# A change to a kernel

A Trainium2 kernel in raw Bass. Each change is traced through the code before it is run; then its result is given, and at the end why.

## The inputs

From the reference program:

~~~python
D_MODEL = 1024
BATCH = 1
SEQ = 256
DEPTH = 2
D_MIX = D_MODEL
POOL_WIDTH = D_MIX // 4
POOL_WINDOWS = (2, 4, 8, 16)
POOL_GROUP = POOL_WIDTH // len(POOL_WINDOWS)
QK_NOPE = 128
QK_ROPE = 64
V_HEAD = 128
ATTN_WIDTH = D_MIX - POOL_WIDTH
N_HEADS = ATTN_WIDTH // V_HEAD
Q_LORA = 384
KV_LORA = 256
IN_WIDTH = POOL_WIDTH + Q_LORA + KV_LORA + QK_ROPE
ROPE_THETA = 10000.0
Q_BLOCK = 128
N_EXPERTS = 64
TOP_K = 8
N_GROUPS = 8
TOPK_GROUPS = 4
D_EXPERT = D_MODEL // 4
ROUTED_SCALE = 2.5
DISPATCH_BLOCK = 256
DEEPNORM_ALPHA = (2.0 * DEPTH) ** 0.25
DEEPNORM_BETA = (8.0 * DEPTH) ** -0.25
LN_EPS = 1e-5
RMS_EPS = 1e-6
kernel_name = "hybrid_pool_mla_moe_deepnorm_adaln"
_drawn_inputs = setup_inputs
def setup_inputs(seed: int = 0) -> dict:
    key = jax.random.key(seed)
    ks = jax.random.split(key, 26)
    L, D, E, F = DEPTH, D_MODEL, N_EXPERTS, D_EXPERT
    def nrm(k, shape, scale):
        return jax.random.normal(k, shape, jnp.float32) * scale
    return {
        "x": nrm(ks[0], (BATCH, SEQ, D), 1.0),
        "c": nrm(ks[1], (BATCH, D), 1.0),
        "positions": (jnp.arange(SEQ, dtype=jnp.int32)[None, :]
                      + jax.random.randint(ks[2], (BATCH, 1), 0, 4096, dtype=jnp.int32)),
        "w_ada": nrm(ks[3], (L, D, 6 * D), D ** -0.5),
        "b_ada": nrm(ks[4], (L, 6 * D), 0.01),
        "w_in": nrm(ks[5], (L, D, IN_WIDTH), D ** -0.5),
        "q_norm_g": 1.0 + nrm(ks[6], (L, Q_LORA), 0.01),
        "kv_norm_g": 1.0 + nrm(ks[7], (L, KV_LORA), 0.01),
        "w_uq": nrm(ks[8], (L, Q_LORA, N_HEADS * (QK_NOPE + QK_ROPE)), Q_LORA ** -0.5),
        "w_ukv": nrm(ks[9], (L, KV_LORA, N_HEADS * (QK_NOPE + V_HEAD)), KV_LORA ** -0.5),
        "w_pool": nrm(ks[10], (L, len(POOL_WINDOWS), POOL_GROUP, POOL_GROUP), POOL_GROUP ** -0.5),
        "pool_scale": 1.0 + nrm(ks[11], (L, POOL_WIDTH), 0.1),
        "w_out": nrm(ks[12], (L, D_MIX, D), DEEPNORM_BETA * D_MIX ** -0.5),
        "ln1_g": 1.0 + nrm(ks[13], (L, D), 0.01),
        "ln1_b": nrm(ks[14], (L, D), 0.01),
        "w_router": nrm(ks[15], (L, D, E), D ** -0.5),
        "router_bias": nrm(ks[16], (L, E), 0.01),
        "w_exp_gate": nrm(ks[17], (L, E, D, F), D ** -0.5),
        "w_exp_up": nrm(ks[18], (L, E, D, F), D ** -0.5),
        "w_exp_down": nrm(ks[19], (L, E, F, D), DEEPNORM_BETA * F ** -0.5),
        "w_sh_gate": nrm(ks[20], (L, D, F), D ** -0.5),
        "w_sh_up": nrm(ks[21], (L, D, F), D ** -0.5),
        "w_sh_down": nrm(ks[22], (L, F, D), DEEPNORM_BETA * F ** -0.5),
        "ln2_g": 1.0 + nrm(ks[23], (L, D), 0.01),
        "ln2_b": nrm(ks[24], (L, D), 0.01),
    }
def setup_inputs(seed=0):
    import zlib
    import numpy as np
    out = dict(_drawn_inputs(seed))
    spreads = {}
    factors = {'q_norm_g': 7.072, 'kv_norm_g': 4.11}
    for name, (base, spread) in spreads.items():
        noise = np.random.default_rng([zlib.crc32(name.encode()), seed]).standard_normal(out[name].shape)
        drawn = base * np.exp(spread * noise) if base else spread * noise
        out[name] = __import__('jax').numpy.asarray(drawn.astype(out[name].dtype))
    for name, factor in factors.items():
        out[name] = (out[name] * factor).astype(out[name].dtype)
    return out
~~~

## The kernel

This version passes the check below. Parts that the changes do not touch are left out, as marked.

~~~python
from contextlib import ExitStack
import numpy as np
import concourse.bass as bass
# ... lines 4 to 9 stand in the diff
AX_X = mybir.AxisListType.X
NT = 2
T = NT * P
D = 1024
KT = D // P
L = 2
# ... lines 16 to 19 left out
H = 6
# ... lines 21 to 23 left out
E, NG, TOPG, TOPK = 64, 8, 4, 8
F = 256
FT = F // P
UNIT = 64
RING = 4
ALPHA = (2.0 * L) ** 0.25
LN_EPS, RMS_EPS = 1e-5, 1e-6
ROUTED = 2.5
SCALE = float(QW) ** -0.5
# ... lines 33 to 54 stand in the diff
    c[:, C_ID:C_ID + P] = np.eye(P)
    causal = np.where(i[:, None] >= i[None, :], 0.0, NEG)
    c[:, C_MASK:C_MASK + P] = causal
    c[:, C_MASK + 2 * P:C_MASK + 3 * P] = causal
    c[:, C_UP:C_UP + P] = i[:, None] < i[None, :]
    c[:, C_ONE:C_ONE + P] = 1.0
# ... lines 61 to 67 stand in the diff
        inside = (t[:, None] <= t[None, :]) & (t[:, None] > t[None, :] - w)
        band[k] = inside / np.minimum(t + 1, w)[None, :] - np.eye(T)
    first = band[:, :P, :].transpose(1, 0, 2).reshape(P, -1)
    second = band[:, P:, P:].transpose(1, 0, 2).reshape(P, -1)
    return c, np.ascontiguousarray(np.concatenate([first, second], axis=1).astype(np.float32))
def decoder_trunk(nc, x, c, positions, w_ada, b_ada, w_in, q_norm_g, kv_norm_g, w_uq, w_ukv, w_pool,
                  pool_scale, w_out, ln1_g, ln1_b, w_router, router_bias, w_exp_gate, w_exp_up,
                  w_exp_down, w_sh_gate, w_sh_up, w_sh_down, ln2_g, ln2_b, consts_dram, band_dram, out):
    mod_dram = nc.dram_tensor("mod_rows", (L, 6 * D), F32, kind="Internal").ap()
    ds = bass.ds
    with ExitStack() as ctx:
        ctx.enter_context(nc.allow_non_contiguous_dma(reason="short vectors laid on partitions"))
        def sb(name, cols, dt=F32, rows=P):
            return ctx.enter_context(nc.sbuf_tensor(name, [rows, cols], dt))
        def sem(name):
# ... lines 83 to 89 stand in the diff
        rows = sb("rows", 5 * D)
        temp = sb("temp", 2 * D)
        const = sb("const", C_N)
        modl = sb("modl", 2 * KT)
        c32 = sb("c32", KT * 32)
# ... lines 95 to 100 stand in the diff
        g_row, lng_row, lnb_row, sc_row, sh_row = (rows[:, i * D:(i + 1) * D] for i in range(5))
# ... lines 102 to 108 stand in the diff
        upper = const[:, C_UP:C_UP + P]
        ones = const[:, C_ONE:C_ONE + P]
        freq = const[:, C_FREQ:C_FREQ + HALF]
        def gate_w(s):
            return ring[:, s * SLOT_W:s * SLOT_W + KT * F].rearrange("p (k f) -> p k f", k=KT)
        def up_w(s):
            return ring[:, s * SLOT_W + KT * F:s * SLOT_W + 2 * KT * F].rearrange("p (k f) -> p k f", k=KT)
        def down_w(s):
            return ring[:, s * SLOT_W + 2 * KT * F:(s + 1) * SLOT_W].rearrange("p (k d) -> p k d", k=FT)
        def gate_up(s):
            return ring[:, s * SLOT_W:s * SLOT_W + 2 * KT * F].rearrange("p (q k f) -> p q k f", q=2, k=KT)
        ada = [ring[:, s * ADA_W:(s + 1) * ADA_W].rearrange("p (g n) -> p g n", g=4) for s in range(ADA_BUFS)]
# ... lines 121 to 133 left out
        latT3 = carve(5 * T).rearrange("p (k t) -> p k t", k=5)
        band_sb = carve(len(WINDOWS) * (T + P))
        band0 = band_sb[:, 0:len(WINDOWS) * T].rearrange("p (g t) -> p g t", t=T)
        band1 = band_sb[:, len(WINDOWS) * T:].rearrange("p (g t) -> p g t", t=P)
        tmT3 = carve(2 * T).rearrange("p (g t) -> p g t", g=2)
        wpool3 = carve(2 * 64).rearrange("p (g d) -> p g d", g=2)
        assert at[0] <= RING * SLOT_W
# ... lines 141 to 145 left out
        sP = temp[:, 0:768].rearrange("p (b n) -> p b n", b=2)
        PT = temp[:, 768:1536].rearrange("p (b n) -> p b n", b=2)
        junk = temp[:, 1536:1536 + QL]
        mt = [0]
        def moe(n):
            mt[0] += n
# ... lines 152 to 172 stand in the diff
        score = rt(0).rearrange("p (j e) -> p j e", j=NT)
        choice = rt(128).rearrange("p (j e) -> p j e", j=NT)
        top2 = rt(256)
        gs = rt(384, NT * NG).rearrange("p (j g) -> p j g", j=NT)
        grank = rt(400, NT * NG).rearrange("p (j g) -> p j g", j=NT)
        cmp1 = rt(512).rearrange("p (j a b) -> p j a b", j=NT, a=NG)
        cmp2 = rt(640).rearrange("p (j a b) -> p j a b", j=NT, a=NG)
        masked = rt(768).rearrange("p (j e) -> p j e", j=NT)
        top8 = rt(896, NT * 8).rearrange("p (j e) -> p j e", j=NT)
        gsum = rt(912, NT)
        grec = rt(914, NT)
        kcnt = temp[0:1, 1024:1024 + E]
# ... lines 185 to 190 stand in the diff
        eps_rms = small[:, 5:6]
        bn = small[:, 16:40].rearrange("p (j s) -> p j s", j=NT)
        mv = small[:, 40:44].rearrange("p (j s) -> p j s", j=NT)
        std = small[:, 44:46]
        rstd = small[:, 46:48]
        nmr = small[:, 48:50]
# ... lines 197 to 203 left out
        cs = sb("cs", NT * ROPE)
# ... lines 205 to 210 left out
        ps = ctx.enter_context(nc.psum_tensor("ps", [P, 8, 512], F32))
        acc3 = ps[:, 0:4, :].rearrange("p (j h) n -> p j h n", j=NT)
        B_F, B_T, B_0, B_1 = 4, 5, 6, 7
        names = """consts_in x_in c_in pos_in eps_set cT_done c32_ready bias_in ada_done mod_val_ready
        modT_done modl_ready mod_written
        rope_ready layer_ready xT_done xT_ready win_in proj_done projA_ready projD_ready ssq_ready std_ready
        lat_ready krp_ready band_in tm_done tm_ready lat_done latT_ready krT_done krT_ready vec_in wpool_in pool_done
        pool_ready w2_in jobs_done jobsA_ready jobsD_ready qr_ready qrT_done qrT_ready scores_done s_ready
# ... lines 219 to 226 stand in the diff
        ada_used = [sem(f"ada_used{i}") for i in range(ADA_BUFS)]
        w_landed = [sem(f"w_landed{i}") for i in range(RING)]
        w_free = [sem(f"w_free{i}") for i in range(RING)]
        def passed(eng):
            eng.sem_inc(s["waits_passed"], 1)
# ... lines 232 to 237 stand in the diff
                eng.sem_inc(s[n], B0)
            for n in twice.split():
                eng.sem_inc(s[n], 2 * B0)
            for one in ones:
                eng.sem_inc(one, 1)
        @block.sync
        def _(sp):
            sp.dma_start(c8, c.rearrange("b (k p) -> (b k) p", p=P)).then_inc(s["c_in"], 16)
            sp.dma_start(const[:, :], consts_dram).then_inc(s["consts_in"], 16)
            sp.dma_start(posi, positions.rearrange("b (j p) -> p (b j)", p=P)).then_inc(s["pos_in"], 16)
            sp.dma_start(x3, x.rearrange("b (j p) d -> p (b j) d", p=P)).then_inc(s["x_in"], 16)
            def ada_tiles(l, first, end):
                for t in range(first, end):
                    part, kt = divmod(t, KT)
                    sp.wait_ge(ada_used[t % ADA_BUFS], l * ADA_USES + t // ADA_BUFS + 1)
                    src = w_ada[ds(l, 1), kt * P:(kt + 1) * P, part * ADA_W:(part + 1) * ADA_W]
                    sp.dma_start(ada[t % ADA_BUFS], src.rearrange("a p (g n) -> p (a g) n", g=4)).then_inc(ada_landed[t % ADA_BUFS], 16)
            def ada_bias(l, part):
                src = b_ada[ds(l, 1), part * ADA_W:(part + 1) * ADA_W]
                for g in range(4):
                    sp.dma_start(mod_bias[part][32 * g:32 * g + 32, :],
                                 src[:, g * 512:(g + 1) * 512].to_broadcast([32, 512])).then_inc(s["bias_in"], 16)
            def store_mod(l, part):
                sp.wait_ge(s["mod_val_ready"], l * 3 + part + 1)
                dst = mod_dram[ds(l, 1), part * ADA_W:(part + 1) * ADA_W].rearrange("a (g n) -> (a g) n", g=4)
                sp.dma_start(dst, mod_val[part][0:P:32, :]).then_inc(s["mod_written"], 16)
                sp.wait_ge(s["mod_written"], (l * 2 + part) * 16)
            def lay(w, l):
                return w[ds(l, 1)]
            def expert(slot, l, e):
                sp.dma_start(gate_w(slot), w_exp_gate[ds(l, 1), ds(e, 1)].rearrange("a b (p k) f -> p (a b k) f", k=KT)).then_inc(w_landed[slot], 16)
                sp.dma_start(up_w(slot), w_exp_up[ds(l, 1), ds(e, 1)].rearrange("a b (p k) f -> p (a b k) f", k=KT)).then_inc(w_landed[slot], 16)
                sp.dma_start(down_w(slot), w_exp_down[ds(l, 1), ds(e, 1)].rearrange("a b (k p) d -> p (a b k) d", p=P)).then_inc(w_landed[slot], 16)
            def row(dst, src, sm_):
                sp.dma_start(dst, src.to_broadcast([P, D])).then_inc(sm_, 16)
            with sp.Fori(0, L) as l:
                def mod_row(dst, m, sm_):
                    row(dst, mod_dram[ds(l, 1), m * D:(m + 1) * D], sm_)
                sp.wait_ge(s["sh_free"], l + 1)
                ada_bias(l, 0)
                for k in range(2):
                    sp.wait_ge(w_free[k], l * (E // RING) + 1)
# ... lines 280 to 291 left out
                for g in range(2):
                    sp.dma_start(wpool3[:, g, :], w_pool[ds(l, 1), 2 * g:2 * g + 2].rearrange("a g c d -> (a g c) d")).then_inc(s["wpool_in"], 16)
                sp.dma_start(uq3, lay(w_uq, l).rearrange("a (k p) n -> p (a k) n", p=P)).then_inc(s["w2_in"], 16)
                sp.dma_start(ukv3, lay(w_ukv, l).rearrange("a (k p) n -> p (a k) n", p=P)).then_inc(s["w2_in"], 16)
# ... lines 296 to 300 left out
                row(lnb_row, lay(ln1_b, l), s["rows1_in"])
                ada_tiles(l, 16, 20)
                store_mod(l, 1)
                mod_row(g_row, 2, s["rows1_in"])
                ada_tiles(l, 20, 24)
# ... lines 306 to 311 stand in the diff
                sp.dma_start(gate_w(3), lay(w_sh_gate, l).rearrange("a (p k) f -> p (a k) f", k=KT)).then_inc(s["sh_landed"], 16)
                sp.dma_start(up_w(3), lay(w_sh_up, l).rearrange("a (p k) f -> p (a k) f", k=KT)).then_inc(s["sh_landed"], 16)
                sp.dma_start(down_w(3), lay(w_sh_down, l).rearrange("a (k p) d -> p (a k) d", p=P)).then_inc(s["sh_landed"], 16)
                expert(2, l, 2)
                sp.wait_ge(s["h2_ready"], (l + 1) * NT)
                sp.dma_start(rbias, lay(router_bias, l).to_broadcast([P, E])).then_inc(s["rbias_in"], 16)
                mod_row(g_row, 5, s["rows2_in"])
                row(lng_row, lay(ln2_g, l), s["rows2_in"])
# ... lines 320 to 329 stand in the diff
        @block.tensor
        def _(pe):
            mm = nc.tensor.matmul
            tr = nc.tensor.transpose
            start_counts(pe, "gu_done midT_done ST_done scat_done", "gath_done down_done",
                         [s["mix_done"], s["sh_free"], *ada_used])
            pe.wait_ge(s["consts_in"], 16)
            pe.wait_ge(s["c_in"], 16)
            tr(ps[:, 4, 0:KT], c8, ident[0:KT, 0:KT]).then_inc(s["cT_done"], 1)
            pe.wait_ge(s["c32_ready"], 1)
            def modulation(l, part):
                for kt in range(KT):
                    t = part * KT + kt
                    pe.wait_ge(ada_landed[t % ADA_BUFS], (l * ADA_USES + t // ADA_BUFS + 1) * 16)
                    passed(pe)
                    for g in range(4):
                        last = mm(ps[32 * g:32 * g + 32, 7, :], c32v[:, kt, :], ada[t % ADA_BUFS][:, g, :],
                                  start=kt == 0, stop=kt == KT - 1)
                    last.then_inc(ada_used[t % ADA_BUFS], 1)
            with pe.Fori(0, L) as l:
# ... lines 350 to 410 left out
                for j in range(NT):
# ... lines 412 to 415 left out
                    last.then_inc(s["jobs_done"], 1)
                n = 2
                for hp in range(H // 2):
# ... lines 419 to 424 left out
                    last.then_inc(s["jobs_done"], 1)
                    n += 1
                for hp in range(H // 2):
# ... lines 428 to 433 left out
                    last.then_inc(s["jobs_done"], 1)
                    n += 1
                for j in range(NT):
                    for hh in range(2):
# ... lines 438 to 441 left out
                        last.then_inc(s["jobs_done"], 1)
# ... lines 443 to 467 left out
                for h in range(H):
# ... lines 469 to 474 left out
                    mm(ps[:, h, P:2 * P], v[1], PT[:, h % 2, 2 * P:3 * P], start=False, stop=True).then_inc(s["pv_done"], 1)
# ... lines 476 to 486 left out
                for kt in range(KT):
                    for j in range(NT):
                        last = tr(ps[:, 4 + kt // 2, (kt % 2) * T + j * P:(kt % 2) * T + (j + 1) * P],
                                  h2p[:, j, kt * P:(kt + 1) * P], ident)
# ... lines 491 to 494 left out
                for j in range(NT):
                    for kt in range(KT):
                        last = mm(ps[:, 4, j * E:(j + 1) * E], xT3[:, kt, j * P:(j + 1) * P], router3[:, kt, :],
                                  start=kt == 0, stop=kt == KT - 1)
                last.then_inc(s["logits_done"], 1)
                pe.wait_ge(s["sh_landed"], (l + 1) * 48)
                for w, b in ((gate_w(3), 5), (up_w(3), 6)):
                    for f in range(FT):
                        for kt in range(KT):
                            last = mm(ps[:, b, f * T:(f + 1) * T], w[:, kt, f * P:(f + 1) * P], xT3[:, kt, :],
                                      start=kt == 0, stop=kt == KT - 1)
                last.then_inc(s["sh_up_done"], 1)
                pe.wait_ge(s["sel_ready"], l + 1)
# ... lines 508 to 515 stand in the diff
                        for half in range(2):
                            last = mm(acc3[:, j, half, :], shmid[:, f, j * P:(j + 1) * P],
                                      down_w(3)[:, f, half * 512:(half + 1) * 512], start=f == 0, stop=f == FT - 1)
                last.then_inc(s["sh_free"], 1)
                def gather(b, half):
                    for kt in range(4 * half, 4 * half + 4):
                        for j in range(NT):
# ... lines 523 to 528 stand in the diff
                b0 = pe.value_load(btab[0:1, 0:1], min_val=B0, max_val=MAXB)
# ... lines 530 to 535 stand in the diff
                        slots = (2 * q, 2 * q + 1)
                        for k in slots:
                            pe.wait_ge(w_landed[k], (l * (E // RING) + i + 1) * 48)
                        passed(pe)
                        with pe.Fori(begin, end) as b:
                            pe.wait_ge(s["hT_ready"], (b + l + 1) * 2)
                            pe.wait_ge(s["y1_ready"], b)
                            passed(pe)
                            for kt in range(KT):
                                for g, k in enumerate(slots):
                                    last = mm(ps[64 * g:64 * g + 64, B_F, :].rearrange("p (q f) -> p q f", q=2),
                                              hTb[:, kt, 64 * g:64 * g + 64], gate_up(k)[:, :, kt, :],
                                              start=kt == 0, stop=kt == KT - 1)
                            last.then_inc(s["gu_done"], 1)
                            pe.wait_ge(s["S_ready"], b + l + 2)
# ... lines 551 to 557 stand in the diff
                            gather(b + 1, 1)
                            def down(half, bank):
                                for f in range(FT):
                                    for g, k in enumerate(slots):
                                        last = mm(ps[64 * g:64 * g + 64, bank, :], midT[:, f, 64 * g:64 * g + 64],
                                                  down_w(k)[:, f, half * 512:(half + 1) * 512], start=f == 0, stop=f == FT - 1)
                                last.then_inc(s["down_done"], 1)
                            pe.wait_ge(s["midT_ready"], b + 1)
# ... lines 566 to 590 stand in the diff
            fn(sinv, ang, ACT.Sin)
            fn(cosv, red, ACT.Sin).then_inc(s["rope_ready"], 1)
            with act.Fori(0, L) as l:
                act.wait_ge(s["modl_ready"], l + 1)
                for kt in range(KT):
                    act.wait_ge(s["xT_done"], l * (KT // 2) + kt // 2 + 1)
                    fn(xT3[:, kt, :], ps[:, 4 + kt // 2, (kt % 2) * T:(kt % 2 + 1) * T], ACT.Identity,
                       scale=modl[:, KT + kt:KT + kt + 1], bias=modl[:, kt:kt + 1]).then_inc(s["xT_ready"], 1)
                act.wait_ge(s["proj_done"], l + 1)
                fn(proj3[:, 0, :].rearrange("p (b n) -> p b n", b=2), ps[:, 0:2, 0:HW], ACT.Copy).then_inc(s["projA_ready"], 1)
                act.wait_ge(s["projA_ready"], l + 1)
                act.wait_ge(s["projD_ready"], l + 1)
                for j in range(NT):
                    fn(junk, proj3[:, j, POOL:POOL + QL], ACT.Square, accum_out=ssq[:, j, 0:1]).then_inc(s["ssq_ready"], 1)
                    act.wait_ge(s["ssq_ready"], l * 4 + 2 * j + 1)
                    fn(junk[:, 0:KVL], proj3[:, j, POOL + QL:POOL + QL + KVL], ACT.Square, accum_out=ssq[:, j, 1:2]).then_inc(s["ssq_ready"], 1)
                    act.wait_ge(s["ssq_ready"], l * 4 + 2 * j + 2)
                fn(rms[:, :, 0], ssq[:, :, 0], ACT.Sqrt, scale=1.0 / QL, bias=eps_rms)
                fn(rms[:, :, 1], ssq[:, :, 1], ACT.Sqrt, scale=1.0 / KVL, bias=eps_rms).then_inc(s["std_ready"], 1)
# ... lines 610 to 615 left out
                fn(krT3, ps[:, 0, :].rearrange("p (v t) -> p v t", v=2), ACT.Copy).then_inc(s["krT_ready"], 1)
                for n in range(2, 12):
                    act.wait_ge(s["jobs_done"], l * 12 + n + 1)
# ... lines 619 to 626 left out
                    fn(dst, src, ACT.Copy).then_inc(s["jobsA_ready"], 1)
                act.wait_ge(s["qrT_done"], l + 1)
                fn(qrT3.rearrange("p h t -> p (h t)"), ps[:, 0:2, :].rearrange("p b n -> p (b n)")[:, 0:3 * T], ACT.Copy).then_inc(s["qrT_ready"], 1)
# ... lines 630 to 634 left out
                def mixed(h):
                    act.wait_ge(s["pv_done"], l * H + h + 1)
                    fn(xT3[:, 2 + h, :], ps[:, h, 0:T], ACT.Copy).then_inc(s["pv_ready"], 1)
                exps(0)
                for h in range(H):
# ... lines 640 to 644 left out
                    fn(PT[:, h % 2, :], ps[:, 6 + h % 2, 0:3 * P], ACT.Copy).then_inc(s["PT_ready"], 1)
# ... lines 646 to 648 left out
                def norm(which):
                    act.wait_ge(s["ln_stats"], 2 * l + which + 1)
                    fn(std, mv[:, :, 1], ACT.Sqrt, bias=eps_ln).then_inc(s["ln_std"], 1)
                    act.wait_ge(s["ln_coef"], 2 * l + which + 1)
                    for j in range(NT):
                        fn(t3[:, j, :], t3[:, j, :], ACT.Identity, scale=rstd[:, j:j + 1], bias=nmr[:, j:j + 1]).then_inc(s["ln_norm"], 1)
                norm(0)
                for b in range(4):
                    act.wait_ge(s["h2T_done"], l * 4 + b + 1)
                    fn(xT3[:, 2 * b:2 * b + 2, :], ps[:, 4 + b, :].rearrange("p (k t) -> p k t", k=2), ACT.Copy).then_inc(s["h2T_ready"], 1)
                act.wait_ge(s["logits_done"], l + 1)
                fn(score.rearrange("p j e -> p (j e)"), ps[:, 4, 0:NT * E], ACT.Exp, scale=-1.0).then_inc(s["esc_ready"], 1)
                act.wait_ge(s["sh_up_done"], l + 1)
                fn(shsil, ps[:, 5, :], ACT.Silu).then_inc(s["shsil_ready"], 1)
                def gathered(b, half):
                    act.wait_ge(s["gath_done"], (b + l) * 2 + half + 1)
                    fn(hTb[:, 4 * half:4 * half + 4, :], ps[:, B_0 + half, :].rearrange("p (k n) -> p k n", k=4), ACT.Copy).then_inc(s["hT_ready"], 1)
                act.wait_ge(s["table_ready"], l + 1)
                passed(act)
                b0 = act.value_load(btab[0:1, 0:1], min_val=B0, max_val=MAXB)
                gathered(b0, 0)
                gathered(b0, 1)
                with act.Fori(0, E // 2) as r:
                    begin, end = blocks(act, r)
                    with act.Fori(begin, end) as b:
                        act.wait_ge(s["gu_done"], b + 1)
                        act.wait_ge(s["mid_ready"], b)
# ... lines 676 to 689 stand in the diff
            pool.wait_ge(s["consts_in"], 16)
            with pool.Fori(0, L) as l:
                def one_hot(count):
                    eng.tensor_tensor(S, iota, Rc.unsqueeze(3).to_broadcast([P, NT, 2, UNIT]), ALU.subtract).then_inc(s["dist_ready"], 1)
                    pool.wait_ge(s["dist_ready"], count)
                    passed(pool)
                    return eng.tensor_scalar(S, S, 0.0, None, ALU.is_equal)
                pool.wait_ge(s["table_ready"], l + 1)
# ... lines 698 to 727 stand in the diff
                dve.wait_ge(s["pro_link"], links[0])
            plink(v.memset(ubase, float(B0)))
            dve.wait_ge(s["pos_in"], 16)
            dve.wait_ge(s["consts_in"], 16)
            plink(v.tensor_copy(posf, posi))
            for j in range(NT):
                ins = v.tensor_scalar(ang[:, j, :], freq, posf[:, j:j + 1], None, ALU.mult)
            plink(ins)
            def reduce_angle(dst, quarter):
                plink(v.tensor_scalar(turns, ang, 0.15915494309189535, 0.25 * quarter, ALU.mult, ALU.add))
                plink(v.tensor_scalar(turns, turns, MAGIC, None, ALU.add))
                plink(v.tensor_scalar(turns, turns, -MAGIC, None, ALU.add))
                src = ang
                for part in TWO_PI_PARTS:
                    plink(v.scalar_tensor_tensor(dst, turns, -part, src, ALU.mult, ALU.add))
                    src = dst
                if quarter:
                    plink(v.tensor_scalar(dst, dst, 1.5707963267948966, None, ALU.add))
                return v.tensor_scalar(dst, dst, 3.1415925, -3.1415925, ALU.min, ALU.max)
            plink(reduce_angle(red, 1))
            reduce_angle(ang, 0).then_inc(s["ang_ready"], 1)
# ... lines 749 to 752 left out
            with dve.Fori(0, L) as l:
                def link(ins, own=False):
                    links[1] += 1
                    ins.then_inc(s["dve_link"], 1)
                    dve.wait_ge(s["dve_link"], l * DVE_LINKS + links[1])
                    if own:
                        passed(dve)
                def mod_value(part, plus_one):
                    dve.wait_ge(ada_used[(part * KT + KT - 1) % ADA_BUFS], l * ADA_USES + (part * KT + KT - 1) // ADA_BUFS + 2)
                    dve.wait_ge(s["bias_in"], (l * 3 + part + 1) * 64)
# ... lines 763 to 768 left out
                mod_value(0, slice(64, 128)).then_inc(s["mod_val_ready"], 1)
# ... lines 770 to 799 left out
                for j in range(NT):
                    dve.wait_ge(s["jobs_done"], l * 12 + j + 1)
# ... lines 802 to 810 left out
                    v.tensor_tensor(rtmp[:, j], q1, si, ALU.mult).then_inc(s["jobsD_ready"], 1)
                    dve.wait_ge(s["jobsD_ready"], l * NT + j + 1)
                    v.tensor_tensor(o2, o2, rtmp[:, j], ALU.add).then_inc(s["qr_ready"], 1)
                dve.wait_ge(s["qrT_done"], l + 1)
                def scores(h):
# ... lines 816 to 821 left out
                    v.tensor_scalar(nmx[:, h, :], mx[:, h, :], -SCALE, None, ALU.mult).then_inc(s["s_ready"], 1)
                scores(0)
                for h in range(H):
# ... lines 825 to 829 left out
                    v.tensor_scalar(sP[:, h % 2, P:3 * P], sP[:, h % 2, P:3 * P], rsm[:, h, 1:2], None, ALU.mult).then_inc(s["probs_ready"], 1)
                def norm(which):
# ... lines 832 to 840 left out
                    v.scalar_tensor_tensor(nmr, mv[:, :, 0], -1.0, rstd, ALU.mult, ALU.mult).then_inc(s["ln_coef"], 1)
                    for j in range(NT):
# ... lines 843 to 845 left out
                        if which == 0:
# ... lines 847 to 849 left out
                            v.tensor_tensor(hv, hv, sh_row.rearrange("p (q k) -> p q k", k=KT), ALU.add).then_inc(s["h2_ready"], 1)
                mod_value(2, slice(0, 64)).then_inc(s["mod_val_ready"], 1)
# ... lines 852 to 878 left out
                keep = grank.rearrange("p j g -> p (j g)").unsqueeze(2).to_broadcast([P, NT * NG, 8])
                drop = gs.rearrange("p j g -> p (j g)").unsqueeze(2).to_broadcast([P, NT * NG, 8])
                link(v.tensor_tensor(m4, ch, keep, ALU.mult))
                link(v.tensor_tensor(m4, m4, drop, ALU.add), own=True)
# ... lines 883 to 885 left out
                for j in range(NT):
                    ins = v.match_replace(sel[:, j, :], top8[:, j, :], masked[:, j, :], -3e38)
                link(ins)
                v.tensor_tensor(sel, sel, masked, ALU.not_equal).then_inc(s["sel_ready"], 1)
                dve.wait_ge(s["sel_ready"], l + 1)
                link(v.tensor_tensor(G, sel, score, ALU.mult))
                link(v.tensor_reduce(gsum, G, AX_X, ALU.add))
                link(v.reciprocal(grec, gsum))
                for j in range(NT):
                    v.tensor_scalar(G[:, j, :], G[:, j, :], grec[:, j:j + 1], ROUTED, ALU.mult, ALU.mult)
                dve.wait_ge(s["shsil_ready"], l + 1)
# ... lines 897 to 905 stand in the diff
                    link(v.tensor_tensor(kcnt, kcnt, kcnt2, ALU.add))
                link(v.tensor_reduce(kmax, kcnt.rearrange("p (r g) -> p r g", g=2), AX_X, ALU.max))
                link(v.tensor_tensor_scan(kcum[:, 0:E // 2], ones[0:1, 0:E // 2], kmax, ubase, ALU.mult, ALU.add))
                v.tensor_copy(btab[0:1, 1:E // 2 + 1], kcum[:, 0:E // 2])
                link(v.tensor_copy(btab[0:1, 0:1], ubase))
# ... lines 911 to 931 stand in the diff
                dve.wait_ge(s["scat_done"], total)
                dve.wait_ge(s["hT_ready"], (total + l + 1) * 2)
                dve.wait_ge(s["rows2_in"], (l + 1) * 48)
                norm(1)
                link(v.tensor_copy(std, rstd))
            assert links[1] == DVE_LINKS, links
# ... lines 938 to 955 left out
~~~

## The check

Each version is built for the chip and then run in the instruction-level simulator with its race detector on. The run must end, and the outputs must be finite and agree with the reference within bounds. A version can fail by a data race, a semaphore race, a deadlock, NaN or inf, wrong values, a read of memory that it has not written, or a refusal by the build. The simulator fills memory that was never written with NaN and refuses most reads of bytes that still belong to an earlier tile.

## Change 1, to the kernel above

~~~diff
--- before.py
+++ after.py
@@ -4,6 +4,7 @@
 from concourse import mybir
 P = 128
 F32 = mybir.dt.float32
+F32R = mybir.dt.float32r
 I32 = mybir.dt.int32
 ALU = mybir.AluOpType
 ACT = mybir.ActivationFunctionType
@@ -33,22 +34,26 @@
 NEG = -1e30
 ADA_W = 2048
 ADA_PARTS = 6 * D // ADA_W
-ADA_BUFS = 6
+ADA_BUFS = 4
 ADA_USES = ADA_PARTS * KT // ADA_BUFS
 TWO_PI_PARTS = (6.28125, 0.0019350051879882812, 3.0199159819567396e-07)
 MAGIC = 12582912.0
 SLOT_W = 3 * KT * F
-DVE_LINKS = 81
+DVE_LINKS = 84
 B0 = 1
 MAXB = B0 + L * (E // 2) * (T // UNIT)
 C_ID = 0
-C_MASK = C_ID + P
+C_GATE = C_ID + P
+C_MASK = C_GATE + NT * 2
 C_UP = C_MASK + 3 * P
 C_ONE = C_UP + P
 C_IOTA = C_ONE + P
 C_FREQ = C_IOTA + UNIT
 C_LT = C_FREQ + HALF
-C_N = C_LT + NG * NG
+C_KEY = C_LT + NG * NG
+C_KEYC = C_KEY + E
+C_NUM = C_KEYC + 1
+C_N = C_NUM + 1
 def shape_constants():
     c = np.zeros((P, C_N), np.float32)
     i = np.arange(P)
@@ -61,7 +66,12 @@
     c[:, C_IOTA:C_IOTA + UNIT] = np.arange(UNIT)[None, :]
     c[:, C_FREQ:C_FREQ + HALF] = (10000.0 ** (-np.arange(HALF) / HALF)).astype(np.float32)[None, :]
     g = np.arange(NG)
-    c[:, C_LT:] = (g[None, :] < g[:, None]).astype(np.float32).reshape(1, -1)
+    e = np.arange(P)
+    key = (E - 1 - e) + np.where(e < RING, (RING - e) * 2.0 ** 20, 0.0)
+    c[:, C_KEY:C_KEY + E] = key[None, :E]
+    c[:, C_KEYC] = key
+    c[:, C_NUM] = e
+    c[:, C_LT:C_LT + NG * NG] = (g[None, :] < g[:, None]).astype(np.float32).reshape(1, -1)
     t = np.arange(T)
     band = np.zeros((len(WINDOWS), T, T), np.float32)
     for k, w in enumerate(WINDOWS):
@@ -83,7 +93,8 @@
             return ctx.enter_context(nc.semaphore(name))
         ring = sb("ring", RING * SLOT_W)
         w1 = sb("w1", KT * D)
-        w2 = sb("w2", 6912)
+        w2 = sb("w2", 4560)
+        scat = ctx.enter_context(nc.sbuf_tensor("scat", [P, T + 2 * D], F32R))
         router_sb = sb("router_sb", KT * E)
         x_sb = sb("x_sb", NT * D)
         xT = sb("xT", KT * T)
@@ -95,6 +106,7 @@
         small = sb("small", 160)
         colv = sb("colv", 8)
         btab = sb("btab", E // 2 + 1, I32, 1)
+        otab = sb("otab", E, I32, 1)
         x3 = x_sb[:, :].rearrange("p (j d) -> p j d", j=NT)
         xT3 = xT[:, :].rearrange("p (k t) -> p k t", k=KT)
         t3 = temp[:, :].rearrange("p (j d) -> p j d", j=NT)
@@ -102,7 +114,7 @@
         win3 = w1[:, 0:KT * INW].rearrange("p (k n) -> p k n", k=KT)
         wout3 = w1[:, :].rearrange("p (k n) -> p k n", k=KT)
         uq3 = w2[:, 0:3 * H * QW].rearrange("p (k n) -> p k n", k=3)
-        ukv3 = w2[:, 3456:3456 + 2 * H * 256].rearrange("p (k n) -> p k n", k=2)
+        ukv3 = ring[:, ADA_BUFS * ADA_W:ADA_BUFS * ADA_W + 2 * H * 256].rearrange("p (k n) -> p k n", k=2)
         router3 = router_sb[:, :].rearrange("p (k e) -> p k e", k=KT)
         ident = const[:, C_ID:C_ID + P]
         mask = const[:, C_MASK:C_MASK + 3 * P]
@@ -152,21 +164,23 @@
             return w2[:, mt[0] - n:mt[0]]
         h2p = moe(NT * D).rearrange("p (j d) -> p j d", j=NT)
         hTb = moe(KT * P).rearrange("p (k n) -> p k n", k=KT)
-        ysb = moe(D)
-        ST = moe(T)
+        ST = scat[:, 0:T]
+        y_hi, y_lo = scat[:, T:T + D], scat[:, T + D:]
         S = moe(NT * P).rearrange("p (j g n) -> p j g n", j=NT, g=2)
-        SG = moe(NT * P).rearrange("p (j g n) -> p j g n", j=NT, g=2)
         sil = moe(F)
         mid = moe(F)
         midT = moe(FT * P).rearrange("p (k n) -> p k n", k=FT)
         R = moe(NT * E).rearrange("p (j e) -> p j e", j=NT)
         G = moe(NT * E).rearrange("p (j e) -> p j e", j=NT)
         Rc = moe(NT * 2).rearrange("p (j g) -> p j g", j=NT)
-        Gc = moe(NT * 2).rearrange("p (j g) -> p j g", j=NT)
+        Gc = const[:, C_GATE:C_GATE + NT * 2].rearrange("p (j g) -> p j g", j=NT)
+        TW = P + NT * 2
+        ident_gates = const[:, C_ID:C_ID + TW]
+        gslot = moe(1)
         sel = moe(NT * E).rearrange("p (j e) -> p j e", j=NT)
-        shmid = moe(FT * T).rearrange("p (k t) -> p k t", k=FT)
+        shmid = hTb[:, 0:4, :].rearrange("p k n -> p (k n)").rearrange("p (k t) -> p k t", k=FT)
         rbias = moe(E)
-        assert mt[0] <= 6912
+        assert mt[0] <= 4560
         shsil = temp[:, 1536:2048]
         def rt(i, n=NT * E):
             return temp[:, i:i + n]
@@ -185,6 +199,10 @@
         kcum = temp[0:1, 1088:1088 + E]
         kcnt2 = temp[0:1, 1160:1160 + E]
         kmax = temp[0:1, 1224:1224 + E // 2]
+        key = rt(1260, E)
+        above = rt(1324, E)
+        place = rt(1388, E)
+        ecol = rt(1452, 3)
         posi = small[:, 0:2].bitcast(I32)
         posf = small[:, 2:4]
         eps_ln = small[:, 4:5]
@@ -219,8 +237,8 @@
         exp_ready probs_ready pT_done PT_ready pv_done pv_ready wout_in mix_done rows1_in rows2_in ln_stats
         ln_std ln_coef ln_norm h2_ready h2T_done h2T_ready router_in rbias_in logits_done esc_ready sh_up_done
         shsil_ready shmid_ready sel_ready rank_done table_ready rg_ready
-        sh_landed S_ready gath_done hT_ready gu_done sil_ready mid_ready SG_ready midT_done midT_ready down_done
-        ST_done ST_ready y0_ready y1_ready scat_done sh_free out_done ang_ready gc_ready rc_ready pro_link
+        sh_landed S_ready gath_done hT_ready gu_done sil_ready mid_ready midT_done midT_ready down_done
+        ST_done ST_ready y0_ready y1_ready scat_done sh_free out_done ang_ready hi_ready y_free count_ready key_ready place_ready order_done gc_ready rc_ready pro_link
         dve_link waits_passed dist_ready""".split()
         s = {n: sem(n) for n in names}
         ada_landed = [sem(f"ada_landed{i}") for i in range(ADA_BUFS)]
@@ -232,6 +250,8 @@
         def blocks(eng, r):
             begin = eng.value_load(btab[0:1, ds(r, 1)], min_val=B0, max_val=MAXB)
             return begin, eng.value_load(btab[0:1, ds(r + 1, 1)], min_val=B0, max_val=MAXB)
+        def placed(eng, place):
+            return eng.value_load(otab[0:1, ds(place, 1)], min_val=0, max_val=E - 1)
         block = ctx.enter_context(nc.Block())
         def start_counts(eng, counts="", twice="", ones=()):
             for n in counts.split():
@@ -306,6 +326,7 @@
                 store_mod(l, 2)
                 mod_row(sc_row, 4, s["rows1_in"])
                 mod_row(sh_row, 3, s["rows1_in"])
+                sp.wait_ge(s["jobs_done"], (l + 1) * 12)
                 for k in range(2):
                     expert(k, l, k)
                 sp.wait_ge(s["pv_ready"], (l + 1) * H)
@@ -320,10 +341,13 @@
                 row(lnb_row, lay(ln2_b, l), s["rows2_in"])
                 sp.wait_ge(s["sh_free"], l + 2)
                 expert(3, l, 3)
+                sp.wait_ge(s["table_ready"], l + 1)
+                passed(sp)
                 with sp.Fori(1, E // RING) as i:
                     for k in range(RING):
+                        e = placed(sp, i * RING + k)
                         sp.wait_ge(w_free[k], l * (E // RING) + i + 1)
-                        expert(k, l, i * RING + k)
+                        expert(k, l, e)
             sp.wait_ge(s["layer_ready"], L + 1)
             sp.dma_start(out.rearrange("b (j p) d -> p (b j) d", p=P), x3).then_inc(s["out_done"], 16)
             sp.wait_ge(s["out_done"], 16)
@@ -508,8 +532,11 @@
                 mm(ps[:, 7, 0:E], upper, sel[:, 0, :], start=True, stop=True)
                 mm(ps[:, 7, E:2 * E], ones, sel[:, 0, :], start=True, stop=False)
                 mm(ps[:, 7, E:2 * E], upper, sel[:, 1, :], start=False, stop=True)
-                mm(ps[0:1, 7, 2 * E:3 * E], ones[:, 0:1], sel[:, 0, :], start=True, stop=False)
-                mm(ps[0:1, 7, 2 * E:3 * E], ones[:, 0:1], sel[:, 1, :], start=False, stop=True).then_inc(s["rank_done"], 1)
+                for j in range(NT):
+                    mm(ps[0:E, 7, 2 * E:3 * E], ones[:, 0:E], sel[:, j, :], start=j == 0, stop=j == 1)
+                for j in range(NT):
+                    last = mm(ps[0:E, 7, 3 * E:3 * E + 1], sel[:, j, :], ones[:, 0:1], start=j == 0, stop=j == 1)
+                last.then_inc(s["rank_done"], 1)
                 pe.wait_ge(s["shmid_ready"], l + 1)
                 for f in range(FT):
                     for j in range(NT):
@@ -523,6 +550,15 @@
                             last = mm(ps[:, B_0 + half, (kt % 4) * P:(kt % 4 + 1) * P], h2p[:, j, kt * P:(kt + 1) * P],
                                       S[:, j].rearrange("p g n -> p (g n)"), start=j == 0, stop=j == NT - 1)
                     last.then_inc(s["gath_done"], 1)
+                pe.wait_ge(s["place_ready"], l + 1)
+                passed(pe)
+                mm(ps[0:1, 7, 4 * E:5 * E], ecol[0:E, 2:3], place[0:E, :], start=True, stop=True)
+                mm(ps[0:1, 7, 5 * E:6 * E], const[0:E, C_NUM:C_NUM + 1], place[0:E, :], start=True, stop=True).then_inc(s["order_done"], 1)
+                def turned(b):
+                    for j in range(NT):
+                        last = mm(ps[:, B_T, j * TW:(j + 1) * TW], S[:, j].rearrange("p g n -> p (g n)"),
+                                  ident_gates, start=True, stop=True)
+                    last.then_inc(s["ST_done"], 1)
                 pe.wait_ge(s["table_ready"], l + 1)
                 pe.wait_ge(s["shmid_ready"], l + 1)
                 passed(pe)
@@ -530,6 +566,7 @@
                 pe.wait_ge(s["S_ready"], b0 + l + 1)
                 gather(b0, 0)
                 gather(b0, 1)
+                turned(b0)
                 with pe.Fori(0, E // RING) as i:
                     for q in range(2):
                         begin, end = blocks(pe, i * 2 + q)
@@ -551,7 +588,7 @@
                             pe.wait_ge(s["y0_ready"], b)
                             gather(b + 1, 0)
                             pe.wait_ge(s["mid_ready"], b + 1)
-                            pe.wait_ge(s["ST_ready"], b)
+                            pe.wait_ge(s["ST_ready"], b + l + 1)
                             for f in range(FT):
                                 last = tr(ps[:, B_T, f * P:(f + 1) * P], mid[:, f * P:(f + 1) * P], ident)
                             last.then_inc(s["midT_done"], 1)
@@ -566,25 +603,22 @@
                             pe.wait_ge(s["hT_ready"], (b + l + 1) * 2 + 1)
                             passed(pe)
                             down(0, B_0)
-                            pe.wait_ge(s["SG_ready"], b + 1)
-                            for j in range(NT):
-                                last = tr(ps[:, B_T, j * P:(j + 1) * P], SG[:, j].rearrange("p g n -> p (g n)"), ident)
-                            last.then_inc(s["ST_done"], 1)
+                            turned(b + 1)
                             down(1, B_F)
-                            pe.wait_ge(s["ST_ready"], b + 1)
                             for half in range(2):
                                 pe.wait_ge(s[f"y{half}_ready"], b + 1)
                                 for j in range(NT):
-                                    last = mm(acc3[:, j, half, :], ST[:, j * P:(j + 1) * P],
-                                              ysb[:, half * 512:(half + 1) * 512], start=False, stop=True,
-                                              skip_group_check=True)
+                                    for part in (y_hi, y_lo):
+                                        last = mm(acc3[:, j, half, :], ST[:, j * P:(j + 1) * P],
+                                                  part[:, half * 512:(half + 1) * 512], start=False, stop=True,
+                                                  skip_group_check=True)
                             last.then_inc(s["scat_done"], 1)
                 last = pe.value_load(btab[0:1, E // 2:E // 2 + 1], min_val=B0, max_val=MAXB)
                 pe.wait_ge(s["hT_ready"], (last + l + 1) * 2)
         @block.scalar
         def _(act):
             fn = nc.scalar.activation
-            start_counts(act, "sil_ready y0_ready", "hT_ready")
+            start_counts(act, "sil_ready", "hT_ready")
             act.wait_ge(s["cT_done"], 1)
             fn(c32v, ps[:, 4, 0:KT].unsqueeze(2).to_broadcast([P, KT, 32]), ACT.Silu).then_inc(s["c32_ready"], 1)
             act.wait_ge(s["ang_ready"], 1)
@@ -676,14 +710,11 @@
                         fn(sil, ps[:, B_F, 0:F], ACT.Silu).then_inc(s["sil_ready"], 1)
                         gathered(b + 1, 0)
                         gathered(b + 1, 1)
-                        act.wait_ge(s["down_done"], b * 2 + 1)
-                        act.wait_ge(s["scat_done"], b)
-                        fn(ysb[:, 0:512], ps[:, B_0, :], ACT.Copy).then_inc(s["y0_ready"], 1)
                 norm(1)
         @block.gpsimd
         def _(pool):
             eng = nc.gpsimd
-            start_counts(pool, "S_ready SG_ready rc_ready dist_ready")
+            start_counts(pool, "S_ready rc_ready dist_ready")
             eng.memset(eps_ln, LN_EPS)
             eng.memset(eps_rms, RMS_EPS).then_inc(s["eps_set"], 1)
             iota = const[:, C_IOTA:C_IOTA + UNIT].unsqueeze(1).unsqueeze(1).to_broadcast([P, NT, 2, UNIT])
@@ -698,30 +729,28 @@
                 passed(pool)
                 with pool.Fori(0, E // 2) as r:
                     begin, end = blocks(pool, r)
-                    pool.wait_ge(s["SG_ready"], begin)
+                    pool.wait_ge(s["ST_done"], begin + l)
                     pool.wait_ge(s["rc_ready"], l * (E // 2) + r + begin)
                     passed(pool)
-                    eng.tensor_copy(Gc, G[:, :, ds(r * 2, 2)]).then_inc(s["gc_ready"], 1)
-                    eng.tensor_copy(Rc, R[:, :, ds(r * 2, 2)]).then_inc(s["rc_ready"], 1)
-                    pool.wait_ge(s["gc_ready"], l * (E // 2) + r + 1)
-                    passed(pool)
+                    for g in range(2):
+                        e = placed(pool, r * 2 + g)
+                        eng.tensor_copy(Gc[:, :, g:g + 1], G[:, :, ds(e, 1)])
+                        last = eng.tensor_copy(Rc[:, :, g:g + 1], R[:, :, ds(e, 1)])
+                    last.then_inc(s["rc_ready"], 1)
                     with pool.Fori(begin, end) as b:
                         pool.wait_ge(s["rc_ready"], l * (E // 2) + r + 1 + b)
-                        pool.wait_ge(s["gath_done"], (b + l) * 2)
+                        pool.wait_ge(s["ST_done"], b + l)
                         one_hot(b + l + 1).then_inc(s["S_ready"], 1)
-                        pool.wait_ge(s["S_ready"], b + l + 1)
-                        pool.wait_ge(s["ST_done"], b)
-                        eng.tensor_tensor(SG, S, Gc.unsqueeze(3).to_broadcast([P, NT, 2, UNIT]), ALU.mult).then_inc(s["SG_ready"], 1)
                         eng.tensor_scalar(Rc, Rc, -float(UNIT), None, ALU.add).then_inc(s["rc_ready"], 1)
                 last = pool.value_load(btab[0:1, E // 2:E // 2 + 1], min_val=B0, max_val=MAXB)
                 pool.wait_ge(s["rc_ready"], (l + 1) * (E // 2) + last)
-                pool.wait_ge(s["gath_done"], (last + l) * 2)
+                pool.wait_ge(s["ST_done"], last + l)
                 one_hot(last + l + 1).then_inc(s["S_ready"], 1)
         @block.vector
         def _(dve):
             v = nc.vector
             links = [0, 0]
-            start_counts(dve, "mid_ready midT_ready ST_ready y1_ready", ones=w_free)
+            start_counts(dve, "mid_ready midT_ready ST_ready y0_ready y1_ready", "hi_ready", ones=w_free)
             def plink(ins):
                 links[0] += 1
                 ins.then_inc(s["pro_link"], 1)
@@ -897,9 +926,17 @@
                 v.tensor_tensor(shmid.rearrange("p k t -> p (k t)"), shsil, ps[:, 6, :], ALU.mult).then_inc(s["shmid_ready"], 1)
                 dve.wait_ge(s["rank_done"], l + 1)
                 rk = ps[:, 7, 0:NT * E].rearrange("p (j e) -> p j e", j=NT)
-                cnt = ps[0:1, 7, NT * E:NT * E + E]
+                v.tensor_copy(ecol[0:E, 2:3], ps[0:E, 7, 3 * E:3 * E + 1])
+                v.scalar_tensor_tensor(ecol[0:E, 0:1], ps[0:E, 7, 3 * E:3 * E + 1], float(E), const[0:E, C_KEYC:C_KEYC + 1], ALU.mult, ALU.add)
+                link(v.scalar_tensor_tensor(key[0:E, :], ps[0:E, 7, 2 * E:3 * E], float(E), const[0:E, C_KEY:C_KEY + E], ALU.mult, ALU.add))
+                link(v.tensor_scalar(above[0:E, :], key[0:E, :], ecol[0:E, 0:1], None, ALU.is_gt))
+                link(v.tensor_reduce(ecol[0:E, 1:2], above[0:E, :], AX_X, ALU.add))
+                v.tensor_scalar(place[0:E, :], const[0:E, C_IOTA:C_IOTA + E], ecol[0:E, 1:2], None, ALU.is_equal).then_inc(s["place_ready"], 1)
                 link(v.scalar_tensor_tensor(R, rk, 1024.0, sel, ALU.add, ALU.mult))
                 v.tensor_scalar(R, R, -1024.0, None, ALU.add)
+                dve.wait_ge(s["order_done"], l + 1)
+                cnt = ps[0:1, 7, 4 * E:5 * E]
+                v.tensor_copy(otab[0:1, :], ps[0:1, 7, 5 * E:6 * E])
                 link(v.tensor_scalar(kcnt, cnt, UNIT + 0.5, 1.0, ALU.is_gt, ALU.add))
                 for k in range(2, T // UNIT):
                     link(v.tensor_scalar(kcnt2, cnt, k * UNIT + 0.5, None, ALU.is_gt))
@@ -911,21 +948,39 @@
                 v.tensor_copy(ubase, kcum[:, E // 2 - 1:E // 2]).then_inc(s["table_ready"], 1)
                 dve.wait_ge(s["table_ready"], l + 1)
                 passed(dve)
+                b0 = dve.value_load(btab[0:1, 0:1], min_val=B0, max_val=MAXB)
+                def turned(b):
+                    dve.wait_ge(s["ST_done"], b + l + 1)
+                    passed(dve)
+                    for g in range(2):
+                        q = slice(g * UNIT, (g + 1) * UNIT)
+                        v.tensor_scalar(gslot[q, :], ps[q, B_T, P + g:P + g + 1],
+                                        ps[q, B_T, TW + P + 2 + g:TW + P + 3 + g], None, ALU.add)
+                    return v.tensor_copy(ST.rearrange("p (j n) -> p j n", j=NT),
+                                         ps[:, B_T, 0:NT * TW].rearrange("p (j n) -> p j n", j=NT)[:, :, 0:P])
+                def parts(b, half, bank):
+                    hi, lo = (y[:, half * 512:(half + 1) * 512] for y in (y_hi, y_lo))
+                    dve.wait_ge(s["down_done"], b * 2 + half + 1)
+                    v.tensor_copy(hi, ps[:, bank, :]).then_inc(s["hi_ready"], 1)
+                    dve.wait_ge(s["hi_ready"], b * 2 + half + 1)
+                    return v.tensor_tensor(lo, ps[:, bank, :], hi.bitcast(F32), ALU.subtract)
+                turned(b0).then_inc(s["ST_ready"], 1)
                 with dve.Fori(0, E // RING) as i:
                     for q in range(2):
                         begin, end = blocks(dve, i * 2 + q)
                         with dve.Fori(begin, end) as b:
                             dve.wait_ge(s["sil_ready"], b + 1)
                             dve.wait_ge(s["midT_done"], b)
-                            v.tensor_tensor(mid, sil, ps[:, B_F, F:2 * F], ALU.mult).then_inc(s["mid_ready"], 1)
+                            dve.wait_ge(s["ST_ready"], b + l + 1)
+                            passed(dve)
+                            v.scalar_tensor_tensor(mid, ps[:, B_F, F:2 * F], gslot, sil, ALU.mult, ALU.mult).then_inc(s["mid_ready"], 1)
                             dve.wait_ge(s["midT_done"], b + 1)
                             dve.wait_ge(s["down_done"], b * 2)
                             v.tensor_copy(midT.rearrange("p k n -> p (k n)"), ps[:, B_T, 0:FT * P]).then_inc(s["midT_ready"], 1)
-                            dve.wait_ge(s["ST_done"], b + 1)
-                            dve.wait_ge(s["scat_done"], b)
-                            v.tensor_copy(ST, ps[:, B_T, 0:T]).then_inc(s["ST_ready"], 1)
-                            dve.wait_ge(s["down_done"], b * 2 + 2)
-                            v.tensor_copy(ysb[:, 512:D], ps[:, B_F, :]).then_inc(s["y1_ready"], 1)
+                            parts(b, 0, B_0).then_inc(s["y0_ready"], 1)
+                            parts(b, 1, B_F).then_inc(s["y1_ready"], 1)
+                            dve.wait_ge(s["scat_done"], b + 1)
+                            turned(b + 1).then_inc(s["ST_ready"], 1)
                         for k in (2 * q, 2 * q + 1):
                             dve.sem_inc(w_free[k], 1)
                 total = dve.value_load(btab[0:1, E // 2:E // 2 + 1], min_val=B0, max_val=MAXB)
~~~

### Trace

1. Hunks, in order.
- F32R is added. ADA_BUFS goes 6→4, DVE_LINKS 81→84. `C_GATE`, `C_KEY`, `C_KEYC`, `C_NUM` are added.
- w2 shrinks to 4560 columns; `scat` [P, 2304] F32R and `otab` [1, 64] I32 are added.
- `ukv3` moves to ring columns 8192..11264.
- ysb, SG and the old ST go. `y_hi`, `y_lo`, `gslot` come in, and `shmid` aliases `hTb[:, 0:4]`. Key, above, place and ecol sit in temp.
- SP gets a `jobs_done` wait and loads experts in the order of `otab`.
- PE gets count matmuls in bank 7, two order matmuls in bank 7, `turned` in bank 5, and a two-part F32R scatter.
- ScalarE loses y0. Pool loses SG and waits on ST_done. DVE gets ranking, `turned` and `parts`.

2. Space. moe adds 2048+1024+256+256+256+256+128+128+4+1+128+64 = 4549 ≤ 4560, and uq3 needs 3456. Printed tensors: 24576 ring, 8192 w1, 4560, 2304, 512, 2048, 2048, 5120, 2048, const 998, 16, 256, 160, 8, 33, 64, 128 = 53071 words, or 212284 bytes. The Trainium skill on SBUF gives about 208 KiB usable. It fits by about 500 bytes as far as printed; lines 205 to 210 are left out.

3. Ada with four buffers. ADA_USES = 24/4 = 6. For part 0 the DVE waits `ada_used[3]` ≥ 0+1+2 = 3: start 1 plus tiles 3 and 7 gives 3. Part 2 in layer 0 waits 5+2 = 7: 1 plus six uses. Correct.

4. Is ukv3 overwritten by expert 1 (columns 6144..12288) too early? The ukv readers are jobs, and jobs number 2+3+3+4 = 12. `sp.wait_ge(s["jobs_done"], (l + 1) * 12)` stands before `expert(k, l, k)`. The start of `carve` is in left-out lines, so its overlap with ukv3 cannot be judged.

5. Order arithmetic. `key` is count*64 + 63 − e plus a bonus up to 2^22, integers exact in fp32 and all distinct. Experts 0 to 3 take places 0 to 3, matching the preloads. `above` summed gives the place; `place` is one-hot; the two matmuls give counts and expert numbers. `ecol[0:E, 2:3]` comes from `sel` as lhsT with M=64. Each DVE instruction there has at most one PSUM tensor input. Links added: key, above, reduce = 3, so 84 holds.

6. Bank 7 during ordering. The rank matmuls finish and the DVE waits `rank_done`. It then issues `v.tensor_scalar(place[0:E, :], ...).then_inc(s["place_ready"], 1)`, and the next instruction is `link(v.scalar_tensor_tensor(R, rk, 1024.0, sel, ...))`, where `rk = ps[:, 7, 0:NT * E]`. That is a read of bank 7 on all 128 partitions, after the increment.
PE waits `s["place_ready"]` ≥ l+1 and issues `mm(ps[0:1, 7, 4 * E:5 * E], ...)` and `mm(ps[0:1, 7, 5 * E:6 * E], ...)`, writes to bank 7, quadrant 0. Does anything order them? PE's other waits before these matmuls are `sh_landed`, `sel_ready` and `shmid_ready`, all signalled before the R instruction. The DVE waits `order_done` only after R. The link after R is a DVE self-wait that PE never observes.
The columns are disjoint (0..127 against 256..383), but the Trainium skill on PSUM says two engines on one bank and quadrant collide whichever addresses they touch, and that the guard must be by bank. So the pair is unordered.

7. Could timing hide it? PE runs eight 512-column fp32 matmuls for the shared expert between `rank_done` and the `place_ready` wait, while the DVE needs a few small operations. PE may often arrive after R has been read. That is duration, not a semaphore; a detector that goes by ordering still finds the pair.

8. Does the bank's other traffic show the same gap? The later reads of `cnt` and of the expert numbers follow `order_done`, and gather(b0, 1) into bank 7 follows `table_ready`. Only the R read is exposed.

9. Pool counts. ST_done starts at 1 and turned(b) brings it to b+l+1. Pool waits ST_done ≥ begin+l before writing Gc: 1 ≥ 1 on the first trip. For layer 1 begin is the total, and layer 0 ended at total+1 = begin+1. Gathers of the same block precede `turned` on PE, so this also protects S from them. rc_ready: start 1, then 2 for r=0, b=1; layer 1 starts at 32+total. All met.

10. `turned` layout. TW=132, two outputs of 132 columns fit bank 5. Column P+g and column TW+P+2+g match the `(j g)` order of Gc. Both are single start=True matmuls, so clearing bits loses nothing. Bank 5 was read by Silu before `shsil_ready`, then `shmid_ready`, which PE waits for. In the loop, turned(b+1) follows `midT_ready` b+1, and the mid transposes follow `ST_ready` b+l+1.

11. `parts`. hi_ready starts at 2; b=1 needs 3 then 4, equal to 2b+1 and 2b+2. y_hi, y_lo, ST and gslot are rewritten only after `scat_done` b+1. Bank B_0 is reused after y0_ready b, B_F after y1_ready b. Both scatter operands are F32R, and hi+lo keeps the precision.

12. shmid over hTb. PE reads shmid before gather, and ScalarE writes hTb after gath_done, so that closes. In layer 1 the DVE writes shmid after layer 0's `hT_ready` and `scat_done` waits. otab is written before `table_ready`, which SP and Pool wait for; PE's chain covers the rewrite.

13. Weighing. Sums, counts and aliases close on the printed lines. The one open item is step 6: PE writes bank 7 against the DVE's read of ranks for R, released one instruction too early. It is expected as a race report in layer 0, before any value could differ. The remaining doubt is whether disjoint columns of a bank, separated in time, are reported.

Verdict before the run: it fails with a data race (chance of passing: 24 in 100).

### Result

The version failed with a data race.

~~~text
PsumBankConflict: PSUM bank conflict (core 0): PE WRITE(ps) and the earlier DVE READ(ps) both use PSUM bank 7, partitions 0-31, and nothing orders them: the earlier instruction is DVE instruction #165 and engine PE is only synchronized with DVE instructions through #164.
Prior Instruction I-2405 : DVE TensorScalarPtr out=[dt.float32@w2_set+4096:[[4560, 128], [1, 128]]] in=[dt.float32@ps_set+3584:[[4096, 128], [1, 128]], 1024, dt.float32@w2_set+4357:[[4560, 128], [1, 128]]] op0=AluOpType.add reverse0=False op1=AluOpType.mult reverse1=False apply_transpose=False is_tensor_scalar_addr=False is_scalar_tensor_tensor=True is_tensor_tensor_scan=False negate_second_output=False  update:S[dve_link]++1
Current Instruction I-1155 :  PE Matmult out=[dt.float32@ps_set+3840:[[4096, 1], [1, 64]]] in=[dt.float32@temp_set+1388:[[2048, 64], [1, 64]], dt.float32@temp_set+1454:[[2048, 64], [1, 1]]] start_tensor_calc=True stop_tensor_calc=True tile_size=(64, 32) tile_position=(0, 0) 
~~~

## Trying a fix

Step 6 found this fault. The prior DVE instruction #165 is the `R` read of `rk` in bank 7; PE's write from `place` (`temp_set+1388`) knows DVE only through #164, which is the increment of `place_ready`, issued one instruction too early.

~~~diff
--- before.py
+++ after.py
@@ -932,6 +932,6 @@
                 link(v.tensor_scalar(above[0:E, :], key[0:E, :], ecol[0:E, 0:1], None, ALU.is_gt))
                 link(v.tensor_reduce(ecol[0:E, 1:2], above[0:E, :], AX_X, ALU.add))
+                link(v.scalar_tensor_tensor(R, rk, 1024.0, sel, ALU.add, ALU.mult))
                 v.tensor_scalar(place[0:E, :], const[0:E, C_IOTA:C_IOTA + E], ecol[0:E, 1:2], None, ALU.is_equal).then_inc(s["place_ready"], 1)
-                link(v.scalar_tensor_tensor(R, rk, 1024.0, sel, ALU.add, ALU.mult))
                 v.tensor_scalar(R, R, -1024.0, None, ALU.add)
                 dve.wait_ge(s["order_done"], l + 1)
~~~

The linked `R` read now completes before `place` is issued, so `place_ready` covers every earlier DVE read of bank 7. The later reads follow `order_done` and precede `table_ready`. `DVE_LINKS` stays 84, and no space or wait is added, so no deadlock arises from the swap. The remaining risk is a second fault hidden behind this early stop, perhaps in the block loop, the `F32R` scatter or left-out lines; the printed counts close. Chance of passing: 77 in 100.

The patched version passed the check.

The patched version passes the whole check, so the simulator finds the pair ordered and no second fault behind it; it was not run on a chip. The patch cures the fault: the linked read of `rk` comes before `place`, and `place_ready` is raised after both. It gives up the overlap of the R read with PE's two order matmuls and keeps the rest of the change. The printed lines show no other place to mend.

## Why change 1 failed

The deciding rule is stated by the Trainium skill on PSUM: two engines on one bank and quadrant collide even at different columns, so the guard goes by bank and quadrant, or more simply by bank.

Before the change PE had no order matmuls. Its next writes to bank 7 after `rank_done` were the gather's, behind `table_ready`, which the DVE raises after the R read.

A chip is exposed too: the skill describes an error status and wrong data for the reader when the accesses overlap. That timing was not run.

The trace in hindsight. Step 6 decided it. Step 7's expectation that the detector goes by ordering held, and step 13's doubt about disjoint columns is answered: the pair is reported. Recounted: 4549 columns in `w2`, 53071 words or 212284 bytes with about 500 to spare, 12 jobs, 3 added links.

Steps 2 and 4 rested partly on left-out lines (lines 205 to 210 and the start of `carve`). The patched version keeps those layouts and passes, so it settles both for the simulator, along with the counts of steps 3 and 9 to 12 and the claim of step 8 that only the R read was exposed.

To carry over. When a change adds TensorE writes to a PSUM bank that another engine also reads or writes, check each of that engine's accesses in the same bank and quadrant, whatever the columns: a semaphore must order it before the new writes or after them. A semaphore that PE waits on covers only the accesses issued up to the instruction that raises it.
